# A change to a kernel

A Trainium2 kernel in raw Bass for eight cores. Each change is traced through the code before it is run; then its result is given, and at the end why.

## The reference

~~~python
import jax, jax.numpy as jnp
from jax import lax
import numpy as np
D_MODEL = 1024
BATCH = 8
SEQ = 2048
DEPTH = 2
GRID_W = 64
CTX_LEN = 256
N_HEADS = 8
HEAD_DIM = 64
ATTN_W = N_HEADS * HEAD_DIM
CONV_W = 512
CONV_K = 3
NA_ROWS = 8
NA_COLS = 16
D_FF = 2816
N_EXPERTS = 8
TOP_K = 2
N_DENSE = (DEPTH + 1) // 2
N_MOE = DEPTH // 2
PROJ_W = 3 * ATTN_W + 3 * CONV_W
EPS = 1e-6
NEG_INF = -1e30
kernel_name = "hybrid_natten_shortconv_moe_dit_block"
def rmsnorm(x, g):
    xf = x.astype(jnp.float32)
    y = xf * lax.rsqrt(jnp.mean(xf * xf, axis=-1, keepdims=True) + EPS)
    return y.astype(x.dtype) * g
def modulate(x, g, shift, scale):
    return rmsnorm(x, g) * (1 + scale) + shift
def heads(t):
    return t.reshape(*t.shape[:-1], N_HEADS, HEAD_DIM)
def split_proj(p):
    a, cw = ATTN_W, CONV_W
    q = p[..., :a]
    k = p[..., a:2 * a]
    v = p[..., 2 * a:3 * a]
    bg = p[..., 3 * a:3 * a + cw]
    cg = p[..., 3 * a + cw:3 * a + 2 * cw]
    u = p[..., 3 * a + 2 * cw:]
    return q, k, v, bg, cg, u
def neighbourhood_attention(q, k, v, k_ctx, v_ctx, rpb):
    b, s, h, dh = q.shape
    rows = s // GRID_W
    kh = min(NA_ROWS, rows)
    scale = dh ** -0.5
    q = q.reshape(b, rows, GRID_W, h, dh)
    k = k.reshape(b, rows, GRID_W, h, dh)
    v = v.reshape(b, rows, GRID_W, h, dh)
    r = jnp.arange(rows)
    row_start = jnp.clip(r - kh // 2, 0, rows - kh)
    key_rows = row_start[:, None] + jnp.arange(kh)[None, :]
    k_rows = k[:, key_rows]
    v_rows = v[:, key_rows]
    col = jnp.arange(GRID_W)
    col_start = jnp.clip(col - NA_COLS // 2, 0, GRID_W - NA_COLS)
    in_win = (col[None, :] >= col_start[:, None]) & (col[None, :] < col_start[:, None] + NA_COLS)
    dr = key_rows - r[:, None]
    dc = jnp.clip(col[None, :] - col[:, None], -(NA_COLS - 1), NA_COLS - 1)
    bias = rpb[:, (dr + NA_ROWS - 1)[:, None, :, None], (dc + NA_COLS - 1)[None, :, None, :]]
    s_loc = jnp.einsum('brchd,briwhd->bhrciw', q, k_rows).astype(jnp.float32) * scale + bias[None].astype(jnp.float32)
    s_loc = jnp.where(in_win[:, None, :], s_loc, NEG_INF)
    s_ctx = jnp.einsum('brchd,blhd->bhrcl', q, k_ctx).astype(jnp.float32) * scale
    n_loc = kh * GRID_W
    p = jax.nn.softmax(jnp.concatenate([s_loc.reshape(b, h, rows, GRID_W, n_loc), s_ctx], axis=-1), axis=-1).astype(v.dtype)
    p_loc = p[..., :n_loc].reshape(b, h, rows, GRID_W, kh, GRID_W)
    p_ctx = p[..., n_loc:]
    o = jnp.einsum('bhrciw,briwhd->brchd', p_loc, v_rows) + jnp.einsum('bhrcl,blhd->brchd', p_ctx, v_ctx)
    return o.reshape(b, s, h * dh)
def context_attention(q, k, v):
    b, l, h, dh = q.shape
    s = jnp.einsum('blhd,bmhd->bhlm', q, k).astype(jnp.float32) * (dh ** -0.5)
    p = jax.nn.softmax(s, axis=-1).astype(v.dtype)
    return jnp.einsum('bhlm,bmhd->blhd', p, v).reshape(b, l, h * dh)
def short_conv(u, bg, cg, w_conv):
    s = u.shape[1]
    z = jnp.pad(cg * u, ((0, 0), (CONV_K // 2, CONV_K // 2), (0, 0)))
    y = z[:, 0:s] * w_conv[0]
    for tap in range(1, CONV_K):
        y = y + z[:, tap:tap + s] * w_conv[tap]
    return bg * y
def merge_branches(h, y_attn, y_conv, w_attn_out, w_conv_out, w_gate, b_gate, w_out):
    gates = jax.nn.sigmoid(h @ w_gate + b_gate)
    merged = gates[..., :D_MODEL] * (y_attn @ w_attn_out) + gates[..., D_MODEL:] * (y_conv @ w_conv_out)
    return merged @ w_out
def swiglu(h, wg, wu, wd):
    return (jax.nn.silu(h @ wg) * (h @ wu)) @ wd
def moe_swiglu(h, w_router, w_exp_gate, w_exp_up, w_exp_down):
    logits = (h @ w_router).astype(jnp.float32)
    top_val, top_idx = lax.top_k(logits, TOP_K)
    top_p = jax.nn.softmax(top_val, axis=-1)
    combine = jnp.einsum('...k,...ke->...e', top_p, jax.nn.one_hot(top_idx, N_EXPERTS, dtype=jnp.float32)).astype(h.dtype)
    y = combine[..., 0:1] * swiglu(h, w_exp_gate[0], w_exp_up[0], w_exp_down[0])
    for e in range(1, N_EXPERTS):
        y = y + combine[..., e:e + 1] * swiglu(h, w_exp_gate[e], w_exp_up[e], w_exp_down[e])
    return y
def setup_inputs(seed: int = 0) -> dict:
    key = jax.random.key(seed)
    ks = jax.random.split(key, 26)
    f32 = jnp.float32
    D = D_MODEL
    def nrm(k, shape, scale):
        return jax.random.normal(k, shape, f32) * scale
    return {
        "x": nrm(ks[0], (BATCH, SEQ, D), 1.0),
        "c": nrm(ks[1], (BATCH, D), 1.0),
        "ctx": nrm(ks[2], (BATCH, CTX_LEN, D), 1.0),
        "c_ctx": nrm(ks[3], (D,), 1.0),
        "w_ada": nrm(ks[4], (DEPTH, D, 6 * D), 0.5 * D ** -0.5),
        "b_ada": nrm(ks[5], (DEPTH, 6 * D), 0.02),
        "norm_mix": 1.0 + nrm(ks[6], (DEPTH, D), 0.02),
        "norm_ffn": 1.0 + nrm(ks[7], (DEPTH, D), 0.02),
        "w_in": nrm(ks[8], (DEPTH, D, PROJ_W), D ** -0.5),
        "w_conv": nrm(ks[9], (DEPTH, CONV_K, CONV_W), CONV_K ** -0.5),
        "rpb": nrm(ks[10], (DEPTH, N_HEADS, 2 * NA_ROWS - 1, 2 * NA_COLS - 1), 0.2),
        "w_attn_out": nrm(ks[11], (DEPTH, ATTN_W, D), ATTN_W ** -0.5),
        "w_conv_out": nrm(ks[12], (DEPTH, CONV_W, D), CONV_W ** -0.5),
        "w_gate": nrm(ks[13], (DEPTH, D, 2 * D), D ** -0.5),
        "b_gate": nrm(ks[14], (DEPTH, 2 * D), 0.02),
        "w_out": nrm(ks[15], (DEPTH, D, D), D ** -0.5),
        "w_ffn_gate": nrm(ks[16], (N_DENSE, D, D_FF), D ** -0.5),
        "w_ffn_up": nrm(ks[17], (N_DENSE, D, D_FF), D ** -0.5),
        "w_ffn_down": nrm(ks[18], (N_DENSE, D_FF, D), D_FF ** -0.5),
        "w_router": nrm(ks[19], (N_MOE, D, N_EXPERTS), D ** -0.5),
        "w_exp_gate": nrm(ks[20], (N_MOE, N_EXPERTS, D, D_FF), D ** -0.5),
        "w_exp_up": nrm(ks[21], (N_MOE, N_EXPERTS, D, D_FF), D ** -0.5),
        "w_exp_down": nrm(ks[22], (N_MOE, N_EXPERTS, D_FF, D), D_FF ** -0.5),
        "norm_final": 1.0 + nrm(ks[23], (D,), 0.02),
    }
def reference(x, c, ctx, c_ctx, w_ada, b_ada, norm_mix, norm_ffn, w_in, w_conv, rpb,
              w_attn_out, w_conv_out, w_gate, b_gate, w_out, w_ffn_gate, w_ffn_up, w_ffn_down,
              w_router, w_exp_gate, w_exp_up, w_exp_down, norm_final):
    s_lat = x.shape[1]
    cond_lat = jax.nn.silu(c)
    cond_ctx = jax.nn.silu(c_ctx)
    for l in range(DEPTH):
        last = l == DEPTH - 1
        mod_lat = (cond_lat @ w_ada[l] + b_ada[l])[:, None, :]
        mod_ctx = cond_ctx @ w_ada[l] + b_ada[l]
        sh1, sc1, g1, sh2, sc2, g2 = jnp.split(mod_lat, 6, axis=-1)
        sh1c, sc1c, g1c, sh2c, sc2c, g2c = jnp.split(mod_ctx, 6, axis=-1)
        h = modulate(x, norm_mix[l], sh1, sc1)
        hc = modulate(ctx, norm_mix[l], sh1c, sc1c)
        q, k, v, bg, cg, u = split_proj(h @ w_in[l])
        if last:
            kv_c = hc @ w_in[l][:, ATTN_W:3 * ATTN_W]
            k_c, v_c = kv_c[..., :ATTN_W], kv_c[..., ATTN_W:]
        else:
            q_c, k_c, v_c, bg_c, cg_c, u_c = split_proj(hc @ w_in[l])
        y_attn = neighbourhood_attention(heads(q), heads(k), heads(v), heads(k_c), heads(v_c), rpb[l])
        y_conv = short_conv(u, bg, cg, w_conv[l])
        x = x + g1 * merge_branches(h, y_attn, y_conv, w_attn_out[l], w_conv_out[l], w_gate[l], b_gate[l], w_out[l])
        if not last:
            yc_attn = context_attention(heads(q_c), heads(k_c), heads(v_c))
            yc_conv = short_conv(u_c, bg_c, cg_c, w_conv[l])
            ctx = ctx + g1c * merge_branches(hc, yc_attn, yc_conv, w_attn_out[l], w_conv_out[l], w_gate[l], b_gate[l], w_out[l])
        h = modulate(x, norm_ffn[l], sh2, sc2)
        if not last:
            h = jnp.concatenate([h, modulate(ctx, norm_ffn[l], sh2c, sc2c)], axis=1)
        if l % 2 == 0:
            y = swiglu(h, w_ffn_gate[l // 2], w_ffn_up[l // 2], w_ffn_down[l // 2])
        else:
            y = moe_swiglu(h, w_router[l // 2], w_exp_gate[l // 2], w_exp_up[l // 2], w_exp_down[l // 2])
        x = x + g2 * y[:, :s_lat]
        if not last:
            ctx = ctx + g2c * y[:, s_lat:]
    return rmsnorm(x, norm_final)
~~~

## The kernel

This version passes the check below. Parts that the changes do not touch are left out, as marked.

~~~python
from contextlib import ExitStack
import numpy as np
import concourse.bass as bass
import concourse.mybir as mybir
from concourse.bass_utils import run_bass_kernel_spmd
F32 = mybir.dt.float32
BF16 = mybir.dt.bfloat16
I32 = mybir.dt.int32
AF = mybir.ActivationFunctionType
ALU = mybir.AluOpType
AX = mybir.AxisListType
D = 1024
S_LAT = 2048
L_CTX = 256
T_ALL = S_LAT + L_CTX
DFF = 2816
NE = 8
NV = 304
TILES = [(0, 512), (512, 512), (1024, 512), (1536, 512), (2048, 256)]
NEG = -1e30
NJ = 22
BIG = 1048576.0
GR = [(0, 3), (3, 3), (6, 3), (9, 3), (12, 3), (15, 3), (18, 2), (20, 2)]
WO_GROUPS = [(0, 3), (3, 3), (6, 2)]
HALVES = [[[0, 1], [2, 3, 4]], [[0, 1], [2, 3]]]
TL_ALL = [0, 1, 2, 3, 4]
class Sig:
    def __init__(self, nc, stack, book, name, step=1):
        self.sem = stack.enter_context(nc.semaphore("s_" + name))
        self.n = 0
        self.step = step
        self.old = book.get(name)
        self.new = {}
        book[name] = self.new
    def tick(self, *key):
        self.n += self.step
        self.new[key] = self.n
        return self.step
    def at(self, *key):
        if self.old is None:
            return self.new.get(key, 1)
        return self.old[key]
    def total(self):
        return max(self.old.values()) if self.old else 1
class Eng:
    def __init__(self, e):
        self.e = e
        self.seen = {}
    def wait_ge(self, sig, *key):
        v = sig.at(*key)
        if self.seen.get(sig, 0) < v:
            self.e.wait_ge(sig.sem, v)
            self.seen[sig] = v
    def wait_all(self, sig):
        v = sig.total()
        if self.seen.get(sig, 0) < v:
            self.e.wait_ge(sig.sem, v)
            self.seen[sig] = v
BT = 128
NB = 39
NP = 11
ND = 3
NV3 = 3 * NB
RC = {}
_o = 0
for _n, _w in (("wdesc", 8), ("thr", 128), ("bio", NB), ("sio", NP), ("pio", 1), ("seg", 128), ("iota", 128), ("bth", NB + 1), ("tok", 16), ("dump", 2), ("ust", 128)):
    RC[_n] = (_o, _w)
    _o += _w
NRC = _o
NRCS = NRC - 128
class Arena:
    def __init__(self, nc):
        self.nc = nc
        self.lo = 16512
        self.hi = 229344
    def take(self, name, shape, dt, hi=False):
        size = 4 if dt in (F32, I32) else 2
        for d in shape[1:]:
            size *= d
        size = (size + 31) // 32 * 32
        if hi:
            self.hi -= size
            off = self.hi
        else:
            off = self.lo
            self.lo += size
        if self.lo > self.hi:
            raise ValueError(f"sbuf: {name} {self.lo} {self.hi}")
        return self.nc.alloc_sbuf_tensor_at("s_" + name, shape, dt, offset=off)
class Space:
    pass
def v3(t, a):
    return t.rearrange("p (a b) -> p a b", a=a)
def loc(i, b):
    return NP + i if i < ND and b % 2 else i
def units_of(l):
    u = [(r * 64, min(max(r - 4, 0), 24)) for r in range(32)]
    if l == 0:
        u += [(S_LAT + c * 64, None) for c in range(4)]
    return u
def chunks_of(rsr):
    ch = []
    if rsr is not None:
        if rsr % 2 == 0:
            ch = [(64 + j * 128, 128, rsr // 2 + j) for j in range(4)]
        else:
            ch = [(j * 128, 128, (rsr - 1) // 2 + j) for j in range(4)]
            ch.append((512, 64, (rsr - 1) // 2 + 4))
    return ch + [(576, 128, 16), (704, 128, 17)]
def steps(g, n=1):
    for _ in range(n):
        if g is None or next(g, "END") == "END":
            return
def x_ready(e, K, l, n, k, ti):
    if n == 1:
        e.wait_ge(K.xwo, l, k, ti)
    elif l == 0:
        e.wait_all(K.ldx)
    else:
        e.wait_ge(K.xff, len(GR) - 1, k, ti)
def pe_program(K, pe):
    t = pe.e
    def group(bank, n, lhs, rhs, k=8):
        for i in range(k):
            ins = t.matmul(bank[:, :n], lhsT=lhs(i), rhs=rhs(i), start=(i == 0), stop=(i == k - 1))
        return ins
    def norm(l, n, tiles):
        for ti in tiles:
            N = TILES[ti][1]
# ... lines 130 to 149 left out
    def mod1():
        for m in range(48):
            pe.wait_ge(K.ldada1[m % 8], m)
            slab = v3(K.ada1_t[m % 8][:], 8)
            for k in range(8):
                ins = t.matmul(K.banks[5][:, 2 * m:2 * m + 2], lhsT=slab[:, k, :], rhs=K.condS[:, 2 * k:2 * k + 2], start=(k == 0), stop=(k == 7))
            ins.then_inc(K.mod1.sem, K.mod1.tick(m))
            yield
    def row_bcast(name, b0):
        for h in range(2):
            if h == 0 and name == "abc":
                pe.wait_ge(K.cvb)
            pe.wait_ge(*K.bank_freed[(name, h)])
            for k4 in range(4):
                pe.wait_ge(K.dg, name, h * 4 + k4)
                ins = t.matmul(K.banks[b0 + h][:, k4 * 128:(k4 + 1) * 128], lhsT=K.onesf[:], rhs=K.dg_t[k4 % 2][:], start=True, stop=True)
                ins.then_inc(K.rb.sem, K.rb.tick(name, h * 4 + k4))
# ... lines 167 to 187 left out
    for l in range(2):
# ... lines 189 to 203 left out
        for hp in range(4):
# ... lines 205 to 215 left out
            for ti in TL_ALL:
                N = TILES[ti][1]
# ... lines 218 to 237 left out
            for s in range(-3, nU + 1):
# ... lines 239 to 248 left out
                if 0 <= u < nU:
                    q0, rsr = units[u]
                    S = K.S_t[u % 2]
# ... lines 252 to 284 left out
        for j in range(4):
# ... lines 286 to 288 left out
            for ti in tl_q:
                N = TILES[ti][1]
# ... lines 291 to 368 left out
        for gi, (j0, G) in enumerate(GR):
# ... lines 370 to 374 left out
            for ix in range(6):
                if ix < 5:
                    ti = ix
                    N = TILES[ti][1]
# ... lines 379 to 394 left out
                if ix >= 1:
                    ti = ix - 1
                    N = TILES[ti][1]
# ... lines 398 to 413 left out
    pe.wait_all(K.ldust)
    t.matmul(K.banks[0][:, 0:128], lhsT=K.ust_t[:], rhs=K.Ab, start=True, stop=False)
    t.matmul(K.banks[0][:, 0:128], lhsT=K.onesb[:], rhs=K.Sx, start=False, stop=True).then_inc(K.rk.sem, K.rk.tick())
    for q in range(4):
        pe.wait_ge(K.rmap, q)
        if q == 0:
            pe.wait_ge(K.rt, "slot")
        for c in range(8):
            ins = t.matmul(K.banks[4][:, 0:NV3], lhsT=K.mA[q % 2][:, c * 128:(c + 1) * 128], rhs=K.mR[q % 2][:, c, :], start=(q == 0 and c == 0), stop=(q == 3 and c == 7))
        ins.then_inc(K.mapm.sem, K.mapm.tick(q))
    K.bank_freed[("g2", 0)] = K.bank_freed[("g2", 1)] = (K.rt, "slot")
    row_bcast("g2", 2)
    K.bank_freed[("nf", 0)] = (K.rbev, "g2", 0)
    K.bank_freed[("nf", 1)] = (K.rbev, "g2", 1)
    row_bcast("nf", 2)
    def rows_t(b):
        pe.wait_ge(K.ldh[b % 2], b)
        if b > 0:
            pe.wait_ge(K.hbc, b - 1)
        for k in range(8):
            ins = t.transpose(out=K.ptb[1][:, k * 128:(k + 1) * 128], in_=K.hrow[b % 2][:, k * 128:(k + 1) * 128], identity=K.identb[:])
        ins.then_inc(K.htp.sem, K.htp.tick(b))
    def gate_up(s):
        b, i = divmod(s, NP)
        if i == 0:
            pe.wait_ge(K.hbc, b)
        if s >= 3:
            pe.wait_ge(K.eab, s - 3)
        elif s == 2:
            pe.wait_ge(K.rbev, "g2", 0)
        if b == 0:
            pe.wait_ge(K.ldw1[i])
        else:
            pe.wait_ge(K.ldw[loc(i, b)], b)
        w = v3(K.W[loc(i, b)][:, 0:4096], 8)
        for k in range(8):
            ins = t.matmul(K.banks[s % 3][:, :], lhsT=K.hbT[b % 2][:, k * 128:(k + 1) * 128], rhs=w[:, k, :], start=(k == 0), stop=(k == 7))
        ins.then_inc(K.eg.sem, K.eg.tick(s))
    def act_t(s):
        pe.wait_ge(K.eab, s)
        if s >= 2:
            pe.wait_ge(K.ecp, s - 2)
        for j in range(2):
            ins = t.transpose(out=K.etb[s % 2][:, j * 128:(j + 1) * 128], in_=K.eact[s % 3][:, j * 128:(j + 1) * 128], identity=K.identb[:])
        ins.then_inc(K.etp.sem, K.etp.tick(s))
    def down(s):
        b, i = divmod(s, NP)
        pe.wait_ge(K.ecp, s)
        if i == 0 and b > 0:
            pe.wait_ge(K.eys, b - 1)
        for j in range(2):
            for h in range(2):
                o = 4096 + j * 1024 + h * 512
                ins = t.matmul(K.accs[h][:, :], lhsT=K.eacT[s % 3][:, j * 128:(j + 1) * 128], rhs=K.W[loc(i, b)][:, o:o + 512],
                               start=(i == 0 and j == 0), stop=(i == NP - 1 and j == 1))
        ins.then_inc(K.ed.sem, K.ed.tick(s))
# ... lines 470 to 480 left out
def act_program(K, act):
# ... lines 482 to 536 left out
    def row_bcast(name, dst, b0):
        for h in range(2):
            act.wait_ge(K.rb, name, h * 4 + 3)
            a.activation(out=dst[:, h * 512:(h + 1) * 512], in_=K.banks[b0 + h][:, :], func=AF.Copy).then_inc(K.rbev.sem, K.rbev.tick(name, h))
# ... lines 541 to 544 left out
    for l in range(2):
# ... lines 546 to 604 left out
        for hi, hf in enumerate(HALVES[l]):
# ... lines 606 to 608 left out
            for m in range(8):
                for ti in hf:
                    N = TILES[ti][1]
# ... lines 612 to 631 left out
        for gi, (j0, G) in enumerate(GR):
            for ti in TL_ALL:
                N = TILES[ti][1]
# ... lines 635 to 654 left out
    def rows_copy(b):
        act.wait_ge(K.htp, b)
        if b >= 2:
            act.wait_ge(K.eg, (b - 1) * NP - 1)
        a.activation(out=K.hbT[b % 2][:], in_=K.ptb[1][:, :], func=AF.Copy).then_inc(K.hbc.sem, K.hbc.tick(b))
    act.wait_all(K.ldhx)
    for i in range(2):
        act.wait_all(K.stx[i])
    rows_copy(0)
    for s in range(NB * NP + 1):
# ... lines 665 to 677 left out
        if i == 5 and b + 1 < NB:
            rows_copy(b + 1)
    act.wait_all(K.scat)
    for c in range(1, 16, 2):
        a.dma_start(out=K.xb[c][:], in_=K.xk_d[c * 128:(c + 1) * 128, :]).then_inc(K.ldxb[c].sem, K.ldxb[c].tick(c))
    sst = K.sst
    for c in range(16):
# ... lines 685 to 693 left out
def dve_program(K, dve):
# ... lines 695 to 709 left out
    def mod_finish(l, bank):
        v.tensor_tensor(out=K.modsb[:, l * 96:(l + 1) * 96], in0=bank[:, 0:96], in1=K.vecs[:, 16 + l * 96:16 + (l + 1) * 96], op=ALU.add).then_inc(
            K.modw.sem, K.modw.tick(l))
        dve.wait_ge(K.modw, l)
        for n in range(2):
            no = (208 if n == 0 else 224) + l * 8
            for w in range(2):
                ins = v.scalar_tensor_tensor(out=K.am4[:, l, n, :, w], in0=K.mod4[:, l, 1 + 3 * n, :, w], scalar=1.0, in1=K.vecs[:, no:no + 8], op0=ALU.add, op1=ALU.mult)
                if (n, w) != (1, 1):
                    ins.then_inc(K.modw.sem, K.modw.tick(l, n, w))
                else:
                    ins.then_inc(K.modv.sem, K.modv.tick(l))
    def row_bcast(name, col):
        for k in range(8):
            if k >= 2:
                dve.wait_ge(K.rb, name, k - 2)
            elif name in ("shbc", "nf"):
                dve.wait_ge(K.rb, "abc" if name == "shbc" else "g2", 6 + k)
            v.tensor_scalar(out=K.dg_t[k % 2][:], in0=K.identf[:], scalar1=col(k), scalar2=None, op0=ALU.mult).then_inc(K.dg.sem, K.dg.tick(name, k))
    def tok_norm(cs):
        for c in cs:
# ... lines 731 to 738 left out
            if c > 0:
                dve.wait_ge(K.htk, c - 1)
            v.scalar_tensor_tensor(out=K.tnw[:, :], in0=K.xstg[i][:], scalar=rsc, in1=K.abc[:], op0=ALU.mult, op1=ALU.mult).then_inc(K.tkn.sem, K.tkn.tick(c))
            yield
            dve.wait_ge(K.tkn, c)
# ... lines 744 to 754 left out
    for l in range(2):
# ... lines 756 to 780 left out
        for hp in range(4):
# ... lines 782 to 791 left out
            for s in range(-3, nU + 1):
                u = s + 2
                if 0 <= u < nU:
                    lo = 0 if units[u][1] is not None else 512
                    dve.wait_ge(K.sc, l, hp, u)
                    if u >= 3:
                        dve.wait_ge(K.exd, l, hp, u - 3)
                    v.tensor_reduce(out=K.nmx[u % 3][:], in_=K.S_t[u % 2][:, lo:768], axis=AX.X, op=ALU.max, negate=True).then_inc(K.mx.sem, K.mx.tick(l, hp, u))
                if 0 <= s < nU:
                    n = len(chunks_of(units[s][1]))
                    dve.wait_ge(K.tp, l, hp, s)
                    if s >= 2:
                        dve.wait_ge(K.ov, l, hp, s - 2)
                    v.tensor_copy(out=K.PTs[s % 2][:, 0:n * 128], in_=K.ptb[s % 2][:, 0:n * 128]).then_inc(K.ptc.sem, K.ptc.tick(l, hp, s))
                u = s + 1
                if 0 <= u < nU:
# ... lines 808 to 875 left out
        def residual(gi, ti):
            t0, N = TILES[ti]
            w = 0 if ti < 4 else 1
            for m in range(8):
                dve.wait_ge(K.fd, gi, m, ti)
                if gi > 0:
                    dve.wait_ge(K.xff, gi - 1, m, ti)
                v.scalar_tensor_tensor(out=K.xT[:, m, t0:t0 + N], in0=K.banks[K.bank_of[("fd", gi, m, ti)]][:, :N], scalar=K.modv_t(0, 5, m, w),
                                       in1=K.xT[:, m, t0:t0 + N], op0=ALU.mult, op1=ALU.add).then_inc(K.xff.sem, K.xff.tick(gi, m, ti))
# ... lines 885 to 911 left out
    def done(ins, *key):
        ins.then_inc(K.rt.sem, K.rt.tick(*key))
        dve.wait_ge(K.rt, *key)
    def first_max(src, msk, nm):
        done(v.tensor_reduce(out=ex[0], in_=src, axis=AX.X, op=ALU.max), nm, 0)
        done(v.tensor_tensor(out=tt, in0=src, in1=ex[0].unsqueeze(2).to_broadcast([128, 16, 8]), op=ALU.is_equal), nm, 1)
        done(v.tensor_tensor(out=tt, in0=tt, in1=rcv("wdesc").unsqueeze(1).to_broadcast([128, 16, 8]), op=ALU.mult), nm, 2)
        done(v.tensor_reduce(out=ex[1], in_=tt, axis=AX.X, op=ALU.max), nm, 3)
        done(v.tensor_tensor(out=msk, in0=tt, in1=ex[1].unsqueeze(2).to_broadcast([128, 16, 8]), op=ALU.is_equal), nm, 4)
# ... lines 921 to 964 left out
    done(v.tensor_copy(out=K.gidx[:], in_=mp[:, 0:NB]), "gidx")
    dmp = rcv("dump")
    done(v.tensor_scalar(out=K.mG[:, 0, 0:NB], in0=mp[:, 2 * NB:3 * NB], scalar1=dmp[:, 0:1], scalar2=dmp[:, 1:2], op0=ALU.mult, op1=ALU.add), "dump")
    done(v.tensor_tensor(out=K.sidx[:], in0=K.mG[:, 0, 0:NB], in1=mp[:, 0:NB], op=ALU.add), "sidx")
    done(v.tensor_copy(out=K.sprob[:], in_=mp[:, NB:2 * NB]), "sprob")
# ... lines 970 to 986 left out
    wix = K.widx[:].rearrange("p (b j) -> p b j", b=NB)
    for (bb, j0, j1) in ((b2, 0, ND), (b1, ND, NP)):
        ins = v.scalar_tensor_tensor(out=wix[:, :, j0:j1], in0=bb.unsqueeze(2).to_broadcast([128, NB, j1 - j0]), scalar=rcv("pio"),
                                     in1=rcv("sio")[:, j0:j1].unsqueeze(1).to_broadcast([128, NB, j1 - j0]), op0=ALU.add, op1=ALU.add)
    done(ins, "widx")
    row_bcast("g2", lambda k: K.modv_t(1, 5, k, 0))
    row_bcast("nf", lambda k: K.vcol(240 + k))
    done(v.tensor_copy(out=K.sprob[:], in_=K.sprob[:]), "end")
    for i in range(2):
        dve.wait_all(K.stx[i])
    def evac(b):
        dve.wait_ge(K.ed, b * NP + NP - 1)
        if b == 0:
            dve.wait_ge(K.rbev, "nf", 1)
        if b >= 2:
            dve.wait_ge(K.scat, b - 2)
        for h in range(2):
            ins = v.scalar_tensor_tensor(out=K.yst[b % 2][:, h * 512:(h + 1) * 512], in0=K.accs[h][:, :], scalar=K.sprob[:, b:b + 1], in1=K.abc[:, h * 512:(h + 1) * 512],
                                         op0=ALU.mult, op1=ALU.mult)
        ins.then_inc(K.eys.sem, K.eys.tick(b))
    for s in range(NB * NP):
        b, i = divmod(s, NP)
        dve.wait_ge(K.esl, s)
        if s >= 3:
            dve.wait_ge(K.etp, s - 3)
        v.tensor_tensor(out=K.eact[s % 3][:], in0=K.esil[s % 3][:], in1=K.banks[s % 3][:, 256:512], op=ALU.mult).then_inc(K.eab.sem, K.eab.tick(s))
        if i == 1 and b > 0:
# ... lines 1014 to 1022 left out
def pool_program(K, pool):
    p = pool.e
    p.dma_start(out=K.identb[:], in_=K.ident_d).then_inc(K.ldidb.sem, K.ldidb.tick())
    for cb in range(12):
        if cb >= 3:
            pool.wait_ge(K.mod0, cb - 3)
        p.dma_start(out=K.ada_t[cb % 3][:], in_=K.wada_d[0, cb]).then_inc(K.ldada[cb % 3].sem, K.ldada[cb % 3].tick(cb))
    def ring(l, j):
        sig = K.ldring[l][j % 2]
        if j in (0, 1):
            if l == 0:
                pool.wait_ge(K.modv, 0)
            else:
                pool.wait_all(K.fd)
        elif j <= 5:
            if j - 2 < 4:
                pool.wait_ge(K.proj, l, j - 2, "v", 4)
        elif j < 10:
            pool.wait_ge(K.cp, l, j - 6, "u", TL_ALL[-2] if l else 4)
        else:
            jj = j - 2 - 8
            hi, r = divmod(jj, 11)
            hf = HALVES[l][hi]
            if r < 8:
                pool.wait_ge(K.mg, l, r, hf[-1], 1, "y")
            else:
                m0, cnt = WO_GROUPS[r - 8]
                pool.wait_ge(K.wo, l, m0 + cnt - 1, hf[-1])
        src = j if j < 8 else 8 + (j - 8) % 11
        if src < 16:
            p.dma_start(out=K.ring_t[l][j % 2][:], in_=K.wmix_d[l, src]).then_inc(sig.sem, sig.tick(j))
        else:
            w = 8 * WO_GROUPS[src - 16][1] * 128
            p.dma_start(out=K.ring_t[l][j % 2][:, 0:w], in_=K.wmix_d[l, src][:, 0:w]).then_inc(sig.sem, sig.tick(j))
    def cast(n):
        for i in range(K.ncast, min(K.ncast + n, 2 * NE * NP)):
            p.dma_start(out=K.wb_d[i * 64:(i + 1) * 64, :], in_=K.wexp_d[i * 64:(i + 1) * 64, :]).then_inc(K.cst.sem, K.cst.tick(i))
            K.ncast = i + 1
    def slab1(m):
        if m >= 48:
            return
        sig = K.ldada1[m % 8]
        if m >= 8:
            pool.wait_ge(K.mod1, m - 8)
        else:
            pool.wait_ge(K.modv, 0)
        p.dma_start(out=K.ada1_t[m % 8][:], in_=K.wada1_d[m]).then_inc(sig.sem, sig.tick(m))
    for l in range(2):
        for j in range(2):
            ring(l, j)
        if l == 0:
            for m in range(8):
                slab1(m)
            for hp in range(4):
                ring(0, hp + 2)
                for m in range(12):
                    slab1(12 * hp + 8 + m)
                    cast(1)
        else:
            for j in range(2, 6):
                ring(l, j)
                cast(12)
        for j in range(6, 30):
            ring(l, j)
            cast(1)
        if l == 1:
            break
        pool.wait_ge(K.wo, 0, 7, 4)
        pool.wait_ge(K.xwo, 0, 7, 4)
        for job in range(24):
            gi, i = divmod(job, 3)
            G = GR[gi][1]
            if job >= 6:
                if i < 2:
                    pool.wait_ge(K.fg, GR[gi - 2][0] + GR[gi - 2][1] - 1, 4, "u")
                else:
                    pool.wait_ge(K.fd, gi - 2, 7, 4)
            w = 8 * G * 128 if i < 2 else G * 1024
            sig = K.ldff[job % 6]
            p.dma_start(out=K.ff_t[job % 6][:, 0:w], in_=K.wffn_d[gi, i][:, 0:w]).then_inc(sig.sem, sig.tick(job))
            if job >= 6:
                cast(3)
        p.dma_start(out=K.ust_t[:], in_=K.rc_d[:, NRCS:NRC]).then_inc(K.ldust.sem, K.ldust.tick())
    bnd = p.to_reg(S_LAT + 127)
    bndw = p.to_reg(NE * NP * 128 - 1)
    def rows(b):
        if b >= 2:
            pool.wait_ge(K.htp, b - 2)
        p.indirect_dma_start(out=K.hrow[b % 2][:], out_offset=None, in_=K.hx_d, in_offset=bass.IndirectOffsetOnAxis(ap=K.gidx[:, b:b + 1], axis=0),
                             bounds_check=bnd, oob_is_err=False).then_inc(K.ldh[b % 2].sem, K.ldh[b % 2].tick(b))
    def weights(b, i):
        if i < ND:
            if b >= 2:
                pool.wait_ge(K.ed, (b - 2) * NP + i)
        else:
            pool.wait_ge(K.ed, (b - 1) * NP + i)
        sig, prev = K.ldw[loc(i, b)], b - 2 if i < ND else b - 1
        if prev <= 0:
            pool.wait_ge(K.ldw1[loc(i, b)])
        else:
            pool.wait_ge(sig, prev)
        p.indirect_dma_start(out=K.W[loc(i, b)][:], out_offset=None, in_=K.wb_d, in_offset=bass.IndirectOffsetOnAxis(ap=K.widx[:, b * NP + i:b * NP + i + 1], axis=0),
                             bounds_check=bndw, oob_is_err=False).then_inc(sig.sem, sig.tick(b))
    def scatter(b):
        pool.wait_ge(K.eys, b)
        if b > 0:
            pool.wait_ge(K.scat, b - 1)
        else:
            pool.wait_ge(K.rt, "sidx")
        p.indirect_dma_start(out=K.xk_d, out_offset=bass.IndirectOffsetOnAxis(ap=K.sidx[:, b:b + 1], axis=0), in_=K.yst[b % 2][:], in_offset=None,
                             bounds_check=bnd, oob_is_err=True, compute_op=ALU.add).then_inc(K.scat.sem, K.scat.tick(b))
    pool.wait_ge(K.rt, "gidx")
    pool.wait_all(K.ldhx)
    rows(0)
    rows(1)
    pool.wait_ge(K.rt, "widx")
    for i in range(2):
        pool.wait_all(K.stx[i])
    pool.wait_all(K.stz)
    for b in range(NB):
        if b + 1 < NB:
            for i in range(ND):
                weights(b + 1, i)
        if 1 <= b < NB - 1:
            rows(b + 1)
        if b >= 1:
            scatter(b - 1)
        if b + 1 < NB:
            for i in range(ND, NP):
                weights(b + 1, i)
    scatter(NB - 1)
def first_weights(K, sp, n):
    i = n if n < NP else n - NP
    sp.e.dma_start(out=K.W[n][:], in_=K.wb_d[i * 128:(i + 1) * 128, :]).then_inc(K.ldw1[n].sem, K.ldw1[n].step)
def sp_program(K, sp):
    s = sp.e
    s.dma_start(out=K.vecs[:], in_=K.vecs_d).then_inc(K.ldvec.sem, K.ldvec.tick())
    s.dma_start(out=K.identf[:], in_=K.ident_d).then_inc(K.ldidf.sem, K.ldidf.tick())
    for k in range(8):
        s.dma_start(out=K.xT[:, k, 0:S_LAT], in_=K.xT_d[k * 128:(k + 1) * 128, :]).then_inc(K.ldx.sem, K.ldx.tick(k, 0))
        s.dma_start(out=K.xT[:, k, S_LAT:T_ALL], in_=K.ctxT_d[k * 128:(k + 1) * 128, :]).then_inc(K.ldx.sem, K.ldx.tick(k, 1))
    sp.wait_ge(K.const, 3)
    s.dma_start(out=K.xk_d[S_LAT:S_LAT + 128, :].rearrange("p (a b) -> p a b", a=4), in_=K.zt[:].unsqueeze(1).to_broadcast([128, 4, 256])).then_inc(K.stz.sem, K.stz.tick())
    for l in range(2):
        if l == 1:
            sp.wait_all(K.fd)
            s.dma_start(out=K.wr_t[:], in_=K.wr_d).then_inc(K.ldwr.sem, K.ldwr.tick())
            s.dma_start(out=K.rc_t[:], in_=K.rc_d[:, 0:NRCS]).then_inc(K.ldrc.sem, K.ldrc.tick())
        else:
            sp.wait_ge(K.modv, 0)
        s.dma_start(out=K.maskt[l][:], in_=K.mask_d[:, 0:64]).then_inc(K.ldmask.sem, K.ldmask.tick(l))
        for hp in range(4):
            if hp > 0:
                sp.wait_ge(K.bias, l, hp - 1)
            s.dma_start(out=K.biasf[l][:], in_=K.bias_d[l][:, hp * 960:(hp + 1) * 960]).then_inc(K.ldbias.sem, K.ldbias.tick(l, hp))
    def store_h(c):
        sp.wait_ge(K.htk, c)
        s.dma_start(out=K.hx_d[c * 128:(c + 1) * 128, :], in_=K.htok(c)).then_inc(K.ldhx.sem, K.ldhx.tick(c))
    for c in range(16):
        if c == 8:
            sp.wait_all(K.wo)
            sp.wait_all(K.mr)
            sp.wait_all(K.cst)
            for i in range(5):
                first_weights(K, sp, i)
        sp.wait_ge(K.xs, c, 1)
        s.dma_start(out=K.xk_d[c * 128:(c + 1) * 128, :], in_=K.xstg[c % 2][:]).then_inc(K.stx[c % 2].sem, K.stx[c % 2].tick(c))
        if c > 0:
            store_h(c - 1)
    store_h(15)
    sp.wait_ge(K.xt, 15, 1)
    sp.wait_ge(K.lgm, 15)
    for i in range(5, NP):
        first_weights(K, sp, i)
    sp.wait_ge(K.rt, "end")
    sp.wait_all(K.mapm)
    sp.wait_all(K.ldhx)
    sp.wait_ge(K.ldh[1], 1)
    for i in range(NP, NP + ND):
        first_weights(K, sp, i)
    sp.wait_all(K.scat)
    for c in range(0, 16, 2):
        s.dma_start(out=K.xb[c][:], in_=K.xk_d[c * 128:(c + 1) * 128, :]).then_inc(K.ldxb[c].sem, K.ldxb[c].tick(c))
    for c in range(16):
        sp.wait_ge(K.ob, c)
        s.dma_start(out=K.out_d[c * 128:(c + 1) * 128, :], in_=K.obt[c % 8][:]).then_inc(K.stout[c % 8].sem, K.stout[c % 8].tick(c))
    for i in range(8):
        sp.wait_all(K.stout[i])
def emit(book):
    nc = bass.Bass("TRN2", target_bir_lowering=False)
    K = Space()
    def din(name, shape):
        return nc.dram_tensor(name, shape, F32, kind="ExternalInput").ap()
    K.xT_d = din("xT", [D, S_LAT])
    K.ctxT_d = din("ctxT", [D, L_CTX])
    K.vecs_d = din("vecs", [128, NV])
    K.ident_d = din("ident", [128, 128])
    K.mask_d = din("mask", [128, 15 * 64])
    K.bias_d = din("biasT", [2, 128, 4 * 15 * 64])
    K.wr_d = din("wr", [128, 64])
    K.wada_d = din("wada", [2, 12, 128, 4096])
    K.wada1_d = din("wadaL1", [48, 128, 1024])
    K.wmix_d = din("wmix", [2, 19, 128, 3072])
    K.wffn_d = din("wffn", [8, 3, 128, 3072])
    K.wexp_d = din("wexp", [NE * NP * 128, 6144])
    K.rc_d = din("rc", [128, NRC])
    K.out_d = nc.dram_tensor("out", [S_LAT, D], F32, kind="ExternalOutput").ap()
    K.wb_d = nc.dram_tensor("wexpb", [NE * NP * 128, 6144], BF16).ap()
    K.hx_d = nc.dram_tensor("htok", [S_LAT, D], BF16).ap()
    K.xk_d = nc.dram_tensor("xtok", [S_LAT + 128, D], F32).ap()
    K.ncast = 0
    K.bank_of, K.proj_freed, K.mg_freed, K.bank_freed, K.zhist, K.mr_hist, K.si_hist, K.last_norm = {}, {}, {}, {}, {}, [], [], None
    with ExitStack() as ctx:
        A = Arena(nc)
        K.xT = A.take("xT", [128, 8, T_ALL], F32, hi=True)
        xoff = A.hi
        K.hT = A.take("hT", [128, 8 * T_ALL], BF16, hi=True)
        hoff = A.hi
        def hv(k, ti):
            t0, N = TILES[ti]
            return K.hT[:, t0 * 8 + k * N:t0 * 8 + (k + 1) * N]
        K.hv = hv
        K.vecs = A.take("vecs", [128, NV], F32)
        K.modsb = A.take("modsb", [128, 192], F32)
        K.amod = A.take("amod", [128, 64], F32)
        K.condS = A.take("condS", [128, 16], BF16)
        K.identf = A.take("identf", [128, 128], F32)
        K.identb = A.take("identb", [128, 128], BF16)
        K.onesb = A.take("onesb", [128, 128], BF16)
        K.onesf = A.take("onesf", [128, 128], F32)
        K.epst = A.take("epst", [128, 1], F32)
        sqoff = A.lo
        K.sqw = A.take("sq", [128, 1024], BF16)
        K.sq_t = [K.sqw[:, i * 512:(i + 1) * 512] for i in range(2)]
        sdrs = A.take("sdrs", [128, 1024], F32)
        K.sd_t, K.rs_t = sdrs[:, 0:512], sdrs[:, 512:1024]
        K.t1w = A.take("t1", [128, 1024], F32)
        K.t1 = [K.t1w[:, i * 512:(i + 1) * 512] for i in range(2)]
        K.lg = A.take("lg", [128, 16, 8], F32)
        lo0 = A.lo
        K.ada_t = [A.take(f"wada{i}", [128, 4096], BF16) for i in range(3)]
# ... lines 1264 to 1267 left out
        K.tnw = A.take("tn", [128, 1024], F32)
        K.tn_t = [K.tnw[:, i * 512:(i + 1) * 512] for i in range(2)]
        ztoff = A.lo
        K.zt = A.take("zt", [128, 256], F32)
        K.xstg = [sdrs, xst1]
        K.mod4 = K.modsb[:].rearrange("p (l i k w) -> p l i k w", l=2, i=6, k=8)
        K.am4 = K.amod[:].rearrange("p (l n k w) -> p l n k w", l=2, n=2, k=8)
        def modv_t(l, idx, k, w):
            o = (l * 48 + idx * 8 + k) * 2 + w
            return K.modsb[:, o:o + 1]
        def av(l, n, k, w):
            o = ((l * 2 + n) * 8 + k) * 2 + w
            return K.amod[:, o:o + 1]
        K.modv_t, K.av = modv_t, av
        K.vcol = lambda o: K.vecs[:, o:o + 1]
        psbig = ctx.enter_context(nc.psum_tensor("psbig", [128, 3072], F32))
        K.banks = [psbig[:, i * 512:(i + 1) * 512] for i in range(6)]
        K.ptb = [ctx.enter_context(nc.psum_tensor(f"ptb{i}", [128, 1024], BF16)) for i in range(2)]
        K.pxf = [K.ptb[i][:].bitcast(F32) for i in range(2)]
        K.S_t = [psbig[:, i * 1024:i * 1024 + 768] for i in range(2)]
        K.O_t = [psbig[:, 2048 + i * 128:2048 + (i + 1) * 128] for i in range(2)]
        K.accs = [K.banks[4], K.banks[5]]
        K.ring_t, K.yaT, K.qT, K.kT, K.Vt, K.biasf, K.biasb, K.maskt, K.bgs, K.zz, K.yt, K.ycT, K.mrg = ([None, None] for _ in range(13))
        base = A.lo
        for l in range(2):
# ... lines 1293 to 1308 left out
            T = S_LAT if l else T_ALL
# ... lines 1310 to 1318 left out
            if l == 0:
# ... lines 1320 to 1325 left out
                K.ada1_t = [A.take(f"rwa{i}", [128, 1024], BF16) for i in range(8)]
            if A.lo > A.hi or base_p > A.hi:
                raise ValueError("sbuf")
            A.lo = m0
# ... lines 1330 to 1332 left out
            K.yt[l] = A.take(f"yt{l}", [128, T], F32)
            K.bgs[l] = A.take(f"bgs{l}", [128, T], BF16)
            A.lo = m1
            K.mrg[l] = A.take(f"mrg{l}", [128, 8, 1024 if l else 1280], BF16)
            if l == 0:
                A.lo = base
                K.ff_t = [A.take(f"rf{i}", [128, 3072], BF16) for i in range(6)]
                K.actb = A.take("actb", [128, 3, T_ALL], BF16)
                K.sil_t = [A.take(f"sil{i}", [128, 512], F32) for i in range(2)]
        woff = [base + i * 12288 for i in range(5)] + [xoff + i * 12288 for i in range(6)] + [hoff + i * 12288 for i in range(3)]
        hrowoff = woff[4] + 12288
        if hrowoff + 4096 > A.hi:
            raise ValueError("sbuf: w %d" % A.hi)
        K.W = [nc.alloc_sbuf_tensor_at(f"s_w{j}", [128, 6144], BF16, offset=woff[j]) for j in range(NP + ND)]
        K.hrow = [nc.alloc_sbuf_tensor_at(f"s_hr{i}", [128, 1024], BF16, offset=hrowoff + i * 2048) for i in range(2)]
        def htok(c):
            o = (c // 4) * 4096 + (c % 4) * 1024
            return K.hT[:, o:o + 1024]
        K.htok = htok
        K.dg_t = [K.t1w[:, i * 128:(i + 1) * 128] for i in range(2)]
        K.scr = nc.alloc_sbuf_tensor_at("s_scr", [128, 1024], F32, offset=hoff + 32768)
        e8 = lambda x: x.rearrange("p (c e) -> p c e", e=8)
        K.m1, K.m2, K.tt, K.lg2 = [e8(K.scr[:, i * 128:(i + 1) * 128]) for i in range(4)]
        K.ex = [K.scr[:, 512 + i * 16:512 + (i + 1) * 16] for i in range(8)]
        K.em = [K.scr[:, 640 + i * 8:640 + (i + 1) * 8] for i in range(8)]
        K.cmpt = K.scr[:, 768:768 + 128]
        K.mb = K.scr[:, 896:904]
        K.mA = [nc.alloc_sbuf_tensor_at(f"s_ma{i}", [128, 1024], F32, offset=hoff + i * 4096)[:] for i in range(2)]
        K.mR = [nc.alloc_sbuf_tensor_at(f"s_mr{i}", [128, 8, NV3], F32, offset=hoff + 8192 + i * 3744)[:] for i in range(2)]
        K.mG = nc.alloc_sbuf_tensor_at("s_mg", [128, 8, NB + 1], F32, offset=hoff + 8192 + 7488)[:]
        K.Ab, K.Sx, K.Tb = K.sqw[:, 0:128], K.sqw[:, 128:256], K.sqw[:, 256:264]
        K.yst = [sdrs, K.t1w]
        K.hbT = [nc.alloc_sbuf_tensor_at(f"s_hb{i}", [128, 1024], BF16, offset=tnoff + i * 2048) for i in range(2)]
        K.esil = [nc.alloc_sbuf_tensor_at(f"s_sl{i}", [128, 256], F32, offset=r1off + i * 1024) for i in range(3)]
        K.eact = [nc.alloc_sbuf_tensor_at(f"s_ab{i}", [128, 256], BF16, offset=r1off + 3072 + i * 512 if i < 2 else sqoff) for i in range(3)]
        K.eacT = [nc.alloc_sbuf_tensor_at(f"s_at{i}", [128, 256], BF16, offset=sqoff + 512 + i * 512) for i in range(3)]
        K.etb = [K.ptb[0], K.banks[3].bitcast(BF16)]
        K.xb = [nc.alloc_sbuf_tensor_at(f"s_xb{i}", [128, 1024], F32, offset=xoff + i * 4096) for i in range(16)]
        K.obt = [nc.alloc_sbuf_tensor_at(f"s_ob{i}", [128, 1024], F32, offset=base + i * 4096) for i in range(8)]
        def sig(name, step=1):
            return Sig(nc, ctx, book, name, step)
        K.const, K.cond, K.mod0, K.mod1, K.modw, K.modv = (sig(n) for n in ("const", "cond", "mod0", "mod1", "modw", "modv"))
        K.sq, K.ss, K.sd, K.rs, K.tn, K.h = (sig(n) for n in ("sq", "ss", "sd", "rs", "tn", "h"))
        K.proj, K.qv, K.kk, K.bias, K.sc, K.mx, K.exd, K.ri, K.pn, K.tp, K.ptc, K.ov, K.oev, K.pz = (
            sig(n) for n in ("proj", "qv", "kk", "bias", "sc", "mx", "exd", "ri", "pn", "tp", "ptc", "ov", "oev", "pz"))
        K.cp, K.bc, K.z, K.cvs, K.yc, K.mg, K.sg, K.gm, K.mr, K.wo, K.xwo = (
            sig(n) for n in ("cp", "bc", "z", "cvs", "yc", "mg", "sg", "gm", "mr", "wo", "xwo"))
        K.fg, K.sil, K.ab, K.fd, K.xff = (sig(n) for n in ("fg", "sil", "ab", "fd", "xff"))
        K.wp, K.cvm, K.cvb, K.dg, K.rb, K.rbev, K.xt, K.xs, K.st, K.lgm, K.lgt, K.tkn, K.htk = (
            sig(n) for n in ("wp", "cvm", "cvb", "dg", "rb", "rbev", "xt", "xs", "st", "lgm", "lgt", "tkn", "htk"))
        K.rt, K.rk, K.e4, K.eg, K.esl, K.eab, K.ed, K.eys, K.ob = (
            sig(n) for n in ("rt", "rk", "e4", "eg", "esl", "eab", "ed", "eys", "ob"))
        K.rmap, K.mapm, K.htp, K.hbc, K.etp, K.ecp = (sig(n) for n in ("rmap", "mapm", "htp", "hbc", "etp", "ecp"))
        K.cst, K.ldhx = (sig(n, 16) for n in ("cst", "ldhx"))
        K.ldvec, K.ldidf, K.ldidb, K.ldx, K.stz, K.ldwr, K.ldrc, K.ldust, K.ldmask, K.ldbias, K.scat = (
            sig(n, 16) for n in ("ldvec", "ldidf", "ldidb", "ldx", "stz", "ldwr", "ldrc", "ldust", "ldmask", "ldbias", "scat"))
        K.ldada = [sig(f"ldada{i}", 16) for i in range(3)]
        K.ldada1 = [sig(f"ldadb{i}", 16) for i in range(8)]
        K.ldring = [[sig(f"ldring{l}{i}", 16) for i in range(2)] for l in range(2)]
        K.ldff = [sig(f"ldff{i}", 16) for i in range(6)]
        K.ldw = [sig(f"ldw{j}", 16) for j in range(NP + ND)]
        K.ldw1 = [sig(f"ldwf{j}", 16) for j in range(16)]
        for n in range(NP + ND):
            K.ldw1[n].tick()
        K.ldxb = K.ldw1
        K.ldh = [sig(f"ldh{i}", 16) for i in range(2)]
        K.stx = [sig(f"stx{i}", 16) for i in range(2)]
        K.stout = [sig(f"stout{i}", 16) for i in range(8)]
        K.bank_freed.update({(n, h): (K.cvb,) for n in ("abc", "shbc") for h in range(2)})
        pe_program(K, Eng(nc.tensor))
        act_program(K, Eng(nc.scalar))
        dve_program(K, Eng(nc.vector))
        pool_program(K, Eng(nc.gpsimd))
        sp_program(K, Eng(nc.sync))
    return nc
def build():
    book = {}
    emit(book)
    return emit(book)
def _fm(v):
    v = np.asarray(v, np.float32)
    return np.ascontiguousarray(v.reshape(-1, 128).T)
def _prep_shared(inp):
# ... lines 1416 to 1439 left out
    def put(n, v):
        o, w = RC[n]
        rc[:, o:o + w] = np.broadcast_to(v, (128, w))
    put("ust", np.triu(np.ones((128, 128), np.float32), 1))
    put("wdesc", (8.0 - np.arange(8))[None])
    thr = np.tile(np.arange(16) * float(BT), (8, 1))
# ... lines 1446 to 1450 left out
    put("seg", np.tile((np.arange(16) > 0), 8)[None])
# ... lines 1452 to 1456 left out
    def slab(w, k):
        return w.reshape(k, 128, -1).transpose(1, 0, 2)
# ... lines 1459 to 1475 left out
    def ffn_pack(wg, wu, wd, out):
        Gp, Up, Dp = slab(wg, 8), slab(wu, 8), slab(wd, 22)
        for gi, (j0, G) in enumerate(GR):
            out[gi, 0, :, :8 * G * 128] = Gp[:, :, j0 * 128:(j0 + G) * 128].reshape(128, -1)
            out[gi, 1, :, :8 * G * 128] = Up[:, :, j0 * 128:(j0 + G) * 128].reshape(128, -1)
            out[gi, 2, :, :G * 1024] = Dp[:, j0:j0 + G, :].reshape(128, -1)
# ... lines 1482 to 1510 left out
def make_in_maps(inp):
    sh = _prep_shared(inp)
    x = np.asarray(inp["x"], np.float32)
    cx = np.asarray(inp["ctx"], np.float32)
    maps = []
    for b in range(8):
        d = dict(sh)
        d["xT"] = np.ascontiguousarray(x[b].T)
        d["ctxT"] = np.ascontiguousarray(cx[b].T)
        d["vecs"] = _prep_vecs(inp, b)
        maps.append(d)
    return maps
def kernel(**inputs):
    nc = build()
    maps = make_in_maps(inputs)
    res = run_bass_kernel_spmd(nc, maps, core_ids=list(range(8)))
    out = np.stack([r["out"] for r in res.results], axis=0)
    return out.astype(np.float32)
~~~

## The check

Each version is built for the chip and then run in the instruction-level simulator with its race detector on. The run must end, and the outputs must be finite and agree with the reference within bounds. A version can fail by a data race, a semaphore race, a deadlock, NaN or inf, wrong values, a read of memory that it has not written, or a refusal by the build. The simulator fills memory that was never written with NaN and refuses most reads of bytes that still belong to an earlier tile. The race detector takes semaphore waits and drains, with what follows from them, as order. Queue order serves between TensorE's matmuls and transposes, except in the row-tile case below; on another engine it does not order a compute instruction's write after an earlier compute instruction's read, whatever the distance. It also counts as data races, when nothing orders them, two engines on one PSUM bank and 32-partition quadrant, reads included; two matmuls from different row tiles of one tiling mode into one bank and quadrant; and two Pool instructions in which different Q7 cores both read or both write the same 16 partitions, the cores being counted from each operand's start partition. A wait on an engine's compute instruction covers its earlier compute instructions. Most reads of SBUF or PSUM bytes last written under another tensor's name are refused, padding included.

## Change 1, to the kernel above

~~~diff
--- before.py
+++ after.py
@@ -59,7 +59,9 @@
 BT = 128
 NB = 39
 NP = 11
-ND = 3
+ND = 2
+NHR = 4
+NY = 4
 NV3 = 3 * NB
 RC = {}
 _o = 0
@@ -427,11 +429,11 @@
     K.bank_freed[("nf", 1)] = (K.rbev, "g2", 1)
     row_bcast("nf", 2)
     def rows_t(b):
-        pe.wait_ge(K.ldh[b % 2], b)
+        pe.wait_ge(K.ldh[b % NHR], b)
         if b > 0:
             pe.wait_ge(K.hbc, b - 1)
         for k in range(8):
-            ins = t.transpose(out=K.ptb[1][:, k * 128:(k + 1) * 128], in_=K.hrow[b % 2][:, k * 128:(k + 1) * 128], identity=K.identb[:])
+            ins = t.transpose(out=K.ptb[1][:, k * 128:(k + 1) * 128], in_=K.hrow[b % NHR][:, k * 128:(k + 1) * 128], identity=K.identb[:])
         ins.then_inc(K.htp.sem, K.htp.tick(b))
     def gate_up(s):
         b, i = divmod(s, NP)
@@ -998,10 +1000,10 @@
         dve.wait_ge(K.ed, b * NP + NP - 1)
         if b == 0:
             dve.wait_ge(K.rbev, "nf", 1)
-        if b >= 2:
-            dve.wait_ge(K.scat, b - 2)
+        if b >= NY:
+            dve.wait_ge(K.scat, b - NY)
         for h in range(2):
-            ins = v.scalar_tensor_tensor(out=K.yst[b % 2][:, h * 512:(h + 1) * 512], in0=K.accs[h][:, :], scalar=K.sprob[:, b:b + 1], in1=K.abc[:, h * 512:(h + 1) * 512],
+            ins = v.scalar_tensor_tensor(out=K.yst[b % NY][:, h * 512:(h + 1) * 512], in0=K.accs[h][:, :], scalar=K.sprob[:, b:b + 1], in1=K.abc[:, h * 512:(h + 1) * 512],
                                          op0=ALU.mult, op1=ALU.mult)
         ins.then_inc(K.eys.sem, K.eys.tick(b))
     for s in range(NB * NP):
@@ -1077,14 +1079,16 @@
                 ring(0, hp + 2)
                 for m in range(12):
                     slab1(12 * hp + 8 + m)
-                    cast(1)
+                    if m % 3:
+                        cast(1)
         else:
             for j in range(2, 6):
                 ring(l, j)
-                cast(12)
+                cast(11)
         for j in range(6, 30):
             ring(l, j)
-            cast(1)
+            if l == 1 or j < 27:
+                cast(1)
         if l == 1:
             break
         pool.wait_ge(K.wo, 0, 7, 4)
@@ -1100,16 +1104,16 @@
             w = 8 * G * 128 if i < 2 else G * 1024
             sig = K.ldff[job % 6]
             p.dma_start(out=K.ff_t[job % 6][:, 0:w], in_=K.wffn_d[gi, i][:, 0:w]).then_inc(sig.sem, sig.tick(job))
-            if job >= 6:
-                cast(3)
+            if job >= 8:
+                cast(4 if job < 20 else 2)
         p.dma_start(out=K.ust_t[:], in_=K.rc_d[:, NRCS:NRC]).then_inc(K.ldust.sem, K.ldust.tick())
     bnd = p.to_reg(S_LAT + 127)
     bndw = p.to_reg(NE * NP * 128 - 1)
     def rows(b):
-        if b >= 2:
-            pool.wait_ge(K.htp, b - 2)
-        p.indirect_dma_start(out=K.hrow[b % 2][:], out_offset=None, in_=K.hx_d, in_offset=bass.IndirectOffsetOnAxis(ap=K.gidx[:, b:b + 1], axis=0),
-                             bounds_check=bnd, oob_is_err=False).then_inc(K.ldh[b % 2].sem, K.ldh[b % 2].tick(b))
+        if b >= NHR:
+            pool.wait_ge(K.htp, b - NHR)
+        p.indirect_dma_start(out=K.hrow[b % NHR][:], out_offset=None, in_=K.hx_d, in_offset=bass.IndirectOffsetOnAxis(ap=K.gidx[:, b:b + 1], axis=0),
+                             bounds_check=bnd, oob_is_err=False).then_inc(K.ldh[b % NHR].sem, K.ldh[b % NHR].tick(b))
     def weights(b, i):
         if i < ND:
             if b >= 2:
@@ -1129,22 +1133,22 @@
             pool.wait_ge(K.scat, b - 1)
         else:
             pool.wait_ge(K.rt, "sidx")
-        p.indirect_dma_start(out=K.xk_d, out_offset=bass.IndirectOffsetOnAxis(ap=K.sidx[:, b:b + 1], axis=0), in_=K.yst[b % 2][:], in_offset=None,
+        p.indirect_dma_start(out=K.xk_d, out_offset=bass.IndirectOffsetOnAxis(ap=K.sidx[:, b:b + 1], axis=0), in_=K.yst[b % NY][:], in_offset=None,
                              bounds_check=bnd, oob_is_err=True, compute_op=ALU.add).then_inc(K.scat.sem, K.scat.tick(b))
     pool.wait_ge(K.rt, "gidx")
     pool.wait_all(K.ldhx)
-    rows(0)
-    rows(1)
+    for b in range(NHR - 1):
+        rows(b)
     pool.wait_ge(K.rt, "widx")
     for i in range(2):
         pool.wait_all(K.stx[i])
     pool.wait_all(K.stz)
     for b in range(NB):
+        if b + NHR - 1 < NB:
+            rows(b + NHR - 1)
         if b + 1 < NB:
             for i in range(ND):
                 weights(b + 1, i)
-        if 1 <= b < NB - 1:
-            rows(b + 1)
         if b >= 1:
             scatter(b - 1)
         if b + 1 < NB:
@@ -1197,7 +1201,8 @@
     sp.wait_ge(K.rt, "end")
     sp.wait_all(K.mapm)
     sp.wait_all(K.ldhx)
-    sp.wait_ge(K.ldh[1], 1)
+    for i in range(NHR - 1):
+        sp.wait_ge(K.ldh[i], i)
     for i in range(NP, NP + ND):
         first_weights(K, sp, i)
     sp.wait_all(K.scat)
@@ -1339,12 +1344,13 @@
                 K.ff_t = [A.take(f"rf{i}", [128, 3072], BF16) for i in range(6)]
                 K.actb = A.take("actb", [128, 3, T_ALL], BF16)
                 K.sil_t = [A.take(f"sil{i}", [128, 512], F32) for i in range(2)]
-        woff = [base + i * 12288 for i in range(5)] + [xoff + i * 12288 for i in range(6)] + [hoff + i * 12288 for i in range(3)]
+        woff = [base + i * 12288 for i in range(5)] + [xoff + i * 12288 for i in range(6)] + [hoff + i * 12288 for i in range(ND)]
+        x0 = hoff + ND * 12288
         hrowoff = woff[4] + 12288
         if hrowoff + 4096 > A.hi:
             raise ValueError("sbuf: w %d" % A.hi)
         K.W = [nc.alloc_sbuf_tensor_at(f"s_w{j}", [128, 6144], BF16, offset=woff[j]) for j in range(NP + ND)]
-        K.hrow = [nc.alloc_sbuf_tensor_at(f"s_hr{i}", [128, 1024], BF16, offset=hrowoff + i * 2048) for i in range(2)]
+        K.hrow = [nc.alloc_sbuf_tensor_at(f"s_hr{i}", [128, 1024], BF16, offset=(hrowoff + i * 2048 if i < 2 else x0 + (i - 2) * 2048)) for i in range(NHR)]
         def htok(c):
             o = (c // 4) * 4096 + (c % 4) * 1024
             return K.hT[:, o:o + 1024]
@@ -1361,7 +1367,7 @@
         K.mR = [nc.alloc_sbuf_tensor_at(f"s_mr{i}", [128, 8, NV3], F32, offset=hoff + 8192 + i * 3744)[:] for i in range(2)]
         K.mG = nc.alloc_sbuf_tensor_at("s_mg", [128, 8, NB + 1], F32, offset=hoff + 8192 + 7488)[:]
         K.Ab, K.Sx, K.Tb = K.sqw[:, 0:128], K.sqw[:, 128:256], K.sqw[:, 256:264]
-        K.yst = [sdrs, K.t1w]
+        K.yst = [sdrs, K.t1w] + [nc.alloc_sbuf_tensor_at(f"s_ys{i}", [128, 1024], F32, offset=hoff + 28672 + i * 4096) for i in range(2)]
         K.hbT = [nc.alloc_sbuf_tensor_at(f"s_hb{i}", [128, 1024], BF16, offset=tnoff + i * 2048) for i in range(2)]
         K.esil = [nc.alloc_sbuf_tensor_at(f"s_sl{i}", [128, 256], F32, offset=r1off + i * 1024) for i in range(3)]
         K.eact = [nc.alloc_sbuf_tensor_at(f"s_ab{i}", [128, 256], BF16, offset=r1off + 3072 + i * 512 if i < 2 else sqoff) for i in range(3)]
@@ -1395,7 +1401,7 @@
         for n in range(NP + ND):
             K.ldw1[n].tick()
         K.ldxb = K.ldw1
-        K.ldh = [sig(f"ldh{i}", 16) for i in range(2)]
+        K.ldh = [sig(f"ldh{i}", 16) for i in range(NHR)]
         K.stx = [sig(f"stx{i}", 16) for i in range(2)]
         K.stout = [sig(f"stout{i}", 16) for i in range(8)]
         K.bank_freed.update({(n, h): (K.cvb,) for n in ("abc", "shbc") for h in range(2)})
~~~

### Trace

1. Hunks in order.
- `ND` 3→2, `NHR = 4`, `NY = 4`. `ND` enters `loc`, `K.W`, `K.ldw`, `K.ldw1`, `weights` and the `widx` split.
- `rows_t`: `K.ldh` and `K.hrow` indexed `b % NHR`.
- `evac`: `K.yst[b % NY]`, wait on `scat` `b - NY`.
- `cast` counts altered in the layer loops and the FFN jobs.
- `rows`: modulus 4, wait `htp` `b - 4`.
- `scatter` reads `yst[b % NY]`.
- Pool prologue issues rows 0..2; the loop issues `rows(b + 3)` first.
- SP waits `ldh[0..2]` instead of `ldh[1]`.
- SBUF: `woff` gets two slots at `hoff`; `x0`; `hrow[2..3]`; `yst[2..3]`.
- Four `ldh` semaphores.

2. Layout. `xT` is 8·2304·4 = 73728 bytes, so `xoff` = 229344−73728 = 155616. `hT` is 36864 bytes, so `hoff` = 118752. Relative to `hoff`: W[11] 0–12288, W[12] 12288–24576, hrow[2] 24576–26624, hrow[3] 26624–28672, yst[2] 28672–32768, yst[3] 32768–36864. The last byte is exactly `xoff`, and no two of these overlap. All lie where W[13] used to be or earlier. Sharing the same bytes: `htok(12..15)` at 24576–32768, and `scr` at 32768–36864. `mA` 0–8192, `mR` to 15680, and `mG` (8·40·4 = 1280) to 16960 stay below x0.

3. Can `rows(2)` or `rows(3)` overwrite `htok(12)` or `htok(13)` while SP still stores them? These gathers now run before `rt "end"`, earlier than W[13] was written. Pool first does `pool.wait_ge(K.rt, "gidx")` and `pool.wait_all(K.ldhx)`; the second covers completion of all 16 stores. `store_h` waits `htk`, so the writers of `htok` are behind it too. Router work still open between "gidx" and "end" uses, of this region, `scr`, `mG`, `mA[0]` and `mR[0]`, outside 24576–28672. Closed by `wait_all(K.ldhx)`.

4. Do evac(2) and evac(3) race with old contents? yst[2] covers `htok(14..15)`. evac(2) waits `ed` 2·11+10 = 32; PE got there through `ldh`, whose gathers Pool issued after `ldhx`. The stores are therefore ordered before it. yst[3] covers `scr`, whose uses by DVE are covered by its waits on `rt` ticks up to "end". PE and other readers feeding the maps precede `mapm`, on which "gidx" depends by data. Same-engine WAR on DVE needs a wait, and the `rt` wait is one. Who writes before scatter reads? Both 512-column halves of `yst[b % NY]` are written under that name, and `eys` follows the second. No stale name remains.

5. yst ring. b=0..3 fill slots 0..3 with no scat wait. b=4 waits `scat` 0 (16), b=20 waits scat 16, b=38 waits scat 34. Slot b%4 was last read by scatter(b−4). Each scatter waits `scat` b−1 before issue, so only one accumulating DMA is in flight and the count cannot be filled by a later one. The Trainium skill's DMA page warns of two in-flight DMAs sharing a semaphore; that is excluded here. Slot 1 (`t1w`) carries `dg_t`, and evac(0) waits `rbev "nf",1`, ahead of evac(1).

6. hrow ring. Prologue rows 0,1,2; loop b=0 issues rows(3) with no wait; b=1 rows(4) waits htp 0; b=20 rows(23) waits htp 19; b=35 rows(38) waits htp 34. All 39 are issued once. `ldh[0]` counts b=0→16, b=4→32. rows(4) can increment only after htp(0), which required `ldh[0]` ≥ 16, so each wait has one meaning. SP's waits are for 16 on ldh[0], [1], [2], keys present in `book`. `gidx` selects full rows, so hrow[2] is written in every partition provided the indices are in range, as the gidx computation is unchanged.

7. Can the Pool queue block on itself? At iteration b, rows(b+3) wants htp(b−1). Iteration b−1 already waited `ed` (b−1)·11+10, a down of block b−1, whose gate_up needs `hbc` b−1 and thus htp(b−1). It closes for every b ≥ 1. weights(1,0) waits `ldw1[11]`; SP issues that after ldh[0..2], which Pool issued in the prologue. No cycle there.

8. Does i=2, now single buffered, stall the pipe? evac(b−1) runs at DVE s = 11b+1, needing gate_up(b,0) and (b,1). Those slots are loaded ahead by `for i in range(ND)` at iteration b−1. scatter(b−1), at iteration b, thus waits on work whose weights are all issued. weights(b,2) waits `ed` (b−1)·11+2 and comes after scatter(b−2), which needs only s = 11(b−1)+1. If PE's lookahead (left out, lines 470–480) reaches gate_up(b,2) before down(b−1,10), weights(b,2) stands before weights(b,10) in the queue, so no circle forms.

9. W reuse. b=1: slots 11, 12, then 2..10. weights(1,2): wait ed 2, then `ldw1[2]`. weights(2,0): ed 0, ldw1[0]. weights(2,2): ed 13, `ldw[2]`,1. weights(3,0): ed 11, `ldw[11]`,1. Each waits for the last reader and writer of that slot. The `widx` split uses `b2` for j<2 and `b1` for the rest, matching depth 2 for i<2 and depth 1 for i=2. The comparison that builds b1 and b2 is left out; only its column split changes. `ldw1` is pre-ticked for 13 names; `ldxb[13]` now counts 16 where it counted 32, and the two-pass `book` gives its waits the same number, while `first_weights` no longer issues n=13.

10. Does every block of `wb_d` still get cast? The total is 2·8·11 = 176. Layer 0: 4·8 = 32; j=6..26 gives 21 (53). Jobs 8..19: 12·4 = 48 (101); 20..23: 8 (109). Layer 1: 4·11 = 44 (153); j=6..29 would add 24 (177), capped at 176, reached at j=28. `sp.wait_all(K.cst)` therefore asks 2816 and gets it. SP already waits `wo` in full there, and ring j=28 depends only on earlier layer-1 work. There is one spare cast, so no row is left unwritten.

11. Resources: two more `ldh` and one fewer `ldw` semaphore; the printed names total near 147, under the 256 on the core, of which some are reserved. New tensors are bf16 or fp32 in SBUF, 32-byte aligned, used by DMA, PE transpose and DVE, the same uses as slots 0 and 1. `s_hr2`, `s_hr3`, `s_ys0` and `s_ys1` are distinct among printed names.

12. No fault emerges. The riskiest access is the early gather into hrow[2] and hrow[3] over `htok`, closed by `pool.wait_all(K.ldhx)`; next is yst[3] over `scr`, closed by the `rt` waits through "end". The remaining risk sits in left-out lines, such as a later use of `ND`. The forecast is a pass.

Verdict before the run: it passes the check (chance of passing: 90 in 100).

### Result

The version passed the check. It also gave the right result on a Trainium2 chip.

## Why change 1 passed

A near version produced NaN or inf:

~~~text
NonfiniteError: wexpb has 393216 nan elements, 50% of the runs that the gather moves
~~~

From that version to this one:

~~~diff
--- before.py
+++ after.py
@@ -1085,5 +1085,5 @@
             for j in range(2, 6):
                 ring(l, j)
-                cast(10)
+                cast(11)
         for j in range(6, 30):
             ring(l, j)
~~~

The easiest thing to break was the cast budget. `cast(n)` copies 64-row chunks of `wexp_d` into `wb_d` until `2 * NE * NP` = 176 are done, and nothing printed asserts that 176 is reached. `sp.wait_all(K.cst)` waits only for the casts actually issued.

The changed calls give 32 + 21 in layer 0, 48 + 8 in the FFN jobs, and 4·11 = 44 with the new `cast(11)`: 153. The 24 calls at j=6 to 29 in layer 1 would make 177, so the cap is met at j=28, with one call to spare.

With `cast(10)` the sum is 109 + 40 + 24 = 173. Chunks 173, 174 and 175 stay unwritten, and the simulator holds NaN there. Chunk 173 is the second half of the 128-row block 86 (expert 7, i=9). A gather of that block has 64 bad rows of 128, and 64·6144 = 393216 elements, exactly the message's count and its 50%. Likely that gather comes first because i=9 is loaded before i=10, whose block 87 would be wholly unwritten. The message does not name the block.

The rule is from the code and the message: every row the gather can select must have been cast. The moved buffers stay safe through `pool.wait_all(K.ldhx)` and the `rt` waits.

The trace in hindsight. Step 10 decided it: 32 + 21 + 48 + 8 + 44 = 153, then 24 calls against the cap of 176, reached at j=28, and 176·16 = 2816 for `K.cst`. The near run confirms that count. Step 12 ranked the early gather over `htok` as the riskiest access, although the cast budget had the thinner margin, one call. The pass settles in the simulator the doubts about the Pool queue, the slot reuse and the new overlays; the chip run adds a right result there. Steps 8 and 9 leaned on left-out lines: PE's lookahead order and the building of `b1` and `b2`. The semaphore total of 147 in step 11 recounts correctly.

To carry over. When a change redistributes work that is issued in small counted calls, such as `cast`, add the calls up over all loops and compare with the full total. A wait like `wait_all` covers only what was issued and does not show that all rows were written.
